# A change to a kernel

A Trainium2 kernel in Tile. Each change is traced through the code before it is run; then its result is given, and at the end why.

## The inputs

From the reference program:

~~~python
D_MODEL = 2048
BATCH = 1
SEQ = 256
DEPTH = 1
CHUNK = 64
Q_BLOCK = 128
PLE_DIM = 256
EPS = 1e-6
DN_HEADS = 8
DN_HEAD_DIM = 128
DN_WIDTH = DN_HEADS * DN_HEAD_DIM
CONV_K = 4
MLA_HEADS = 8
MLA_NOPE = 128
MLA_ROPE = 64
MLA_V = 128
KV_RANK = 512
MLA_WIDTH = MLA_HEADS * MLA_V
ROPE_BASE = 10000.0
D_FF = 4 * D_MODEL
IN_SIZES = (DN_WIDTH, DN_WIDTH, DN_WIDTH, DN_WIDTH, DN_HEADS, DN_HEADS,
            MLA_HEADS * (MLA_NOPE + MLA_ROPE), KV_RANK, MLA_ROPE, D_MODEL, D_MODEL)
D_IN = sum(IN_SIZES)
kernel_name = "hybrid_gdn_mla_parallel_block"
_drawn_inputs = setup_inputs
def setup_inputs(seed: int = 0) -> dict:
    key = jax.random.key(seed)
    ks = iter(jax.random.split(key, 40))
    f32 = jnp.float32
    def nrm(shape, fan_in):
        return jax.random.normal(next(ks), shape, f32) * (fan_in ** -0.5)
    def gain(n):
        return 1.0 + 0.02 * jax.random.normal(next(ks), (DEPTH, n), f32)
    x = jax.random.normal(next(ks), (BATCH, SEQ, D_MODEL), f32)
    p = jax.random.normal(next(ks), (DEPTH, BATCH, SEQ, PLE_DIM), f32)
    offset = jax.random.randint(next(ks), (BATCH,), 0, 4096, dtype=jnp.int32)
    positions = offset[:, None] + jnp.arange(SEQ, dtype=jnp.int32)[None, :]
    dt = jnp.exp(jax.random.uniform(next(ks), (DEPTH, DN_HEADS), f32,
                                    minval=math.log(1e-3), maxval=math.log(0.1)))
    dt_bias = dt + jnp.log(-jnp.expm1(-dt))
    a_log = jnp.log(jax.random.uniform(next(ks), (DEPTH, DN_HEADS), f32, minval=1.0, maxval=16.0))
    return {
        "x": x,
        "p": p,
        "positions": positions,
        "mix_norm": gain(D_MODEL),
        "w_in": nrm((DEPTH, D_MODEL, D_IN), D_MODEL),
        "conv_w": nrm((DEPTH, CONV_K, 3 * DN_WIDTH), CONV_K),
        "dt_bias": dt_bias,
        "a_log": a_log,
        "dn_out_norm": gain(DN_HEAD_DIM),
        "ckv_norm": gain(KV_RANK),
        "w_kv_up": nrm((DEPTH, KV_RANK, MLA_HEADS * (MLA_NOPE + MLA_V)), KV_RANK),
        "q_nope_norm": gain(MLA_NOPE),
        "q_rope_norm": gain(MLA_ROPE),
        "k_nope_norm": gain(MLA_NOPE),
        "k_rope_norm": gain(MLA_ROPE),
        "w_branch_a": nrm((DEPTH, DN_WIDTH, D_MODEL), DN_WIDTH),
        "w_branch_b": nrm((DEPTH, MLA_WIDTH, D_MODEL), MLA_WIDTH),
        "w_out": nrm((DEPTH, D_MODEL, D_MODEL), D_MODEL),
        "mlp_norm": gain(D_MODEL),
        "w_mlp_up": nrm((DEPTH, D_MODEL, D_FF), D_MODEL),
        "w_mlp_down": nrm((DEPTH, D_FF, D_MODEL), D_FF),
        "ple_norm": gain(D_MODEL),
        "w_ple_gate": nrm((DEPTH, D_MODEL, D_MODEL), D_MODEL),
        "w_ple": nrm((DEPTH, PLE_DIM, D_MODEL), PLE_DIM),
    }
def setup_inputs(seed=0):
    import zlib
    import numpy as np
    out = dict(_drawn_inputs(seed))
    spreads = {}
    factors = {'mix_norm': 4.806,
     'dn_out_norm': 21.584,
     'ckv_norm': 31.628,
     'q_nope_norm': 30.144,
     'q_rope_norm': 49.169,
     'k_nope_norm': 30.826,
     'k_rope_norm': 45.279,
     'mlp_norm': 13.577,
     'ple_norm': 200.0,
     'w_ple_gate': 23.128,
     'p': 8.0,
     'w_ple': 8.0}
    for name, (base, spread) in spreads.items():
        noise = np.random.default_rng([zlib.crc32(name.encode()), seed]).standard_normal(out[name].shape)
        drawn = base * np.exp(spread * noise) if base else spread * noise
        out[name] = __import__('jax').numpy.asarray(drawn.astype(out[name].dtype))
    for name, factor in factors.items():
        out[name] = (out[name] * factor).astype(out[name].dtype)
    return out
~~~

## The kernel

This version passes the check below. Parts that the changes do not touch are left out, as marked.

~~~python
from contextlib import ExitStack
import numpy as np
import concourse.bass as bass
import concourse.tile as tile
from concourse import mybir
from concourse._compat import with_exitstack
F32 = mybir.dt.float32
F32R = mybir.dt.float32r
I32 = mybir.dt.int32
AF = mybir.ActivationFunctionType
ALU = mybir.AluOpType
AX = mybir.AxisListType
PSUM = bass.MemoryType.PSUM
P = 128
T = 256
NT = 2
D = 2048
KD = D // P
EPS = 1e-6
# ... lines 20 to 25 left out
C_K = 1024
C_V = 2048
C_Z = 3072
C_B = 4096
C_MQ = 4112
C_CKV = 5648
C_KR = 6160
C_GA = 6224
C_GB = 8272
LEVELS = (1, 2, 4, 8, 16, 32, 64)
NPIECE = 5
# ... lines 37 to 39 left out
def _constants():
    i = np.arange(P)
    row, col = i[:, None], i[None, :]
    cols, at, n = [], {}, 0
    def put(name, a):
        nonlocal n
        a = np.broadcast_to(np.asarray(a, np.float32), (P, a.shape[-1]))
        at[name] = (n, n + a.shape[-1])
        n += a.shape[-1]
        cols.append(a)
    put("ident", np.eye(P))
    put("c_mid", ((row >= 64) & (row <= col)) * 1.0 - ((col < row) & (row < 64)) * 1.0)
    put("c_from", (row <= col) * 1.0)
    put("c_to", (row > col) * 1.0)
    put("cap", np.where(col >= row, 0.0, -BIG))
    put("blk", np.where((row < 64) & (col >= 64), -BIG, 0.0))
# ... lines 56 to 61 stand in the diff
    pieces, left = [], 1.0 / (2.0 * np.pi)
    for _ in range(NPIECE):
        c = float(_round12(left))
        pieces.append(c)
        left -= c
    put("turn", np.array(pieces)[None])
    return np.ascontiguousarray(np.concatenate(cols, axis=1), np.float32), at
CST, AT = _constants()
@with_exitstack
def hybrid_block(ctx: ExitStack, tc: tile.TileContext, a, dbg=None):
# ... lines 72 to 74 left out
    w_in = a["w_in"][0]
    cpool = ctx.enter_context(tc.tile_pool(name="cpool", bufs=1))
    wpool = ctx.enter_context(tc.tile_pool(name="wpool", bufs=1))
    lpool = ctx.enter_context(tc.tile_pool(name="lpool", bufs=1))
# ... lines 79 to 85 stand in the diff
        return psB.tile([P, 512], F32, tag="ms", name=name)
    def small(n, name, dt=F32):
        return tiny.tile([P, n], dt, tag=f"t{name}", name=name)
# ... lines 89 to 107 stand in the diff
    crow = cpool.tile([96, P], F32, name="crow")
    gcol = {}
    r0 = 0
    for name, n in rows:
        nc.gpsimd.dma_start(grow[r0 : r0 + n, :], a[name][0].rearrange("(r p) -> r p", p=P))
# ... lines 113 to 119 stand in the diff
    nc.gpsimd.dma_start(hw[:, 0:8], a["a_log"][0].partition_broadcast(P))
    nc.gpsimd.dma_start(hw[:, 8:16], a["dt_bias"][0].partition_broadcast(P))
    nc.gpsimd.dma_start(rg[:, 0, :], a["q_rope_norm"][0].partition_broadcast(P))
    nc.gpsimd.dma_start(rg[:, 1, :], a["k_rope_norm"][0].partition_broadcast(P))
    posi = cpool.tile([P, NT], I32, name="posi")
    with nc.allow_non_contiguous_dma(reason="256 positions"):
# ... lines 126 to 136 stand in the diff
    def rsqrt(src, n, mul, add, name, post=None):
        v = small(n, f"{name}v")
        nc.vector.tensor_scalar(v, src, float(mul), float(add), ALU.mult, ALU.add)
        h = small(n, f"{name}h", I32)
        nc.vector.tensor_scalar(h, v.bitcast(I32), 1, None, ALU.logical_shift_right)
        y = small(n, f"{name}y")
        nc.vector.tensor_scalar(y.bitcast(I32), h, -1.0, float(0x5F3759DF), ALU.mult, ALU.add)
        for it in range(3):
            u = small(n, f"{name}u")
            nc.vector.scalar_tensor_tensor(u, y, -0.5, y, ALU.mult, ALU.mult)
            nc.vector.tensor_tensor(u, u, v, ALU.mult)
            y2 = small(n, f"{name}y")
            nc.vector.scalar_tensor_tensor(y2, u, 1.5, y, ALU.add, ALU.mult)
            y = y2
        if post is not None:
            y2 = small(n, f"{name}y")
            nc.vector.tensor_scalar(y2, y, float(post), None, ALU.mult)
            y = y2
        return y
    def split(hi, lo, src, scale=None):
        if scale is None:
            nc.scalar.copy(hi, src)
            nc.vector.tensor_tensor(lo, src, hi.bitcast(F32), ALU.subtract)
# ... lines 160 to 166 stand in the diff
                for tb in range(NT):
                    nc.tensor.transpose(
                        tp[:, k * T + tb * P : k * T + (tb + 1) * P],
                        src[:, tb, (2 * j + k) * P : (2 * j + k + 1) * P],
                        ident,
                    )
            if scales is None:
                split(hi[:, 2 * j : 2 * j + 2, :].rearrange("p a b -> p (a b)"),
                      lo[:, 2 * j : 2 * j + 2, :].rearrange("p a b -> p (a b)"), tp)
            else:
# ... lines 177 to 190 stand in the diff
            self.tiles[n] = (hi, lo)
# ... lines 192 to 215 stand in the diff
        def load(i):
            g, k = steps[i]
            t = wpool.tile([P, 2, 512], F32, tag="raw", name=f"raw{i}", bufs=RAW_BUFS)
# ... lines 219 to 226 left out
        def cut(i):
            g, k = steps[i]
            t = raws.pop(i)[:, :, : g.n]
            hi = wpool.tile([P, 2, 512], F32R, tag="whi", name=f"whi{i}", bufs=SPLIT_BUFS)
            lo = wpool.tile([P, 2, 512], F32R, tag="wlo", name=f"wlo{i}", bufs=SPLIT_BUFS)
            split(hi[:, :, : g.n], lo[:, :, : g.n], t)
            parts[i] = (hi, lo)
# ... lines 234 to 245 stand in the diff
                if g.before:
                    g.before()
                ps = [psA.tile([P, 512], F32, tag="mm", name=f"ps{i}_{tb}") for tb in range(NT)]
# ... lines 249 to 254 stand in the diff
                        nc.tensor.matmul(
# ... lines 256 to 264 stand in the diff
    def total_rsqrt(ss, name):
        tot = small(NT, f"{name}t")
        nc.vector.tensor_reduce(tot, ss, AX.X, ALU.add)
# ... lines 268 to 285 stand in the diff
        posf = small(NT, "posf")
        nc.vector.tensor_copy(posf, posi)
        ang = small(64, "ang")
        for tb in range(NT):
            nc.vector.tensor_scalar(ang[:, tb * 32 : (tb + 1) * 32], C("inv"),
                                    posf[:, tb : tb + 1], None, ALU.mult)
        yield
        a1 = small(64, "ang1", F32R)
        nc.vector.tensor_copy(a1, ang)
        a2 = small(64, "ang2")
        nc.vector.tensor_tensor(a2, ang, a1.bitcast(F32), ALU.subtract)
        prod = mid("prod", shape=(P, 2, NPIECE, 64), tag="trig", bufs=2)
        for i, s in enumerate((a1.bitcast(F32), a2)):
            nc.vector.tensor_tensor(
                prod[:, i], s.unsqueeze(1).to_broadcast([P, NPIECE, 64]),
                C("turn").unsqueeze(2).to_broadcast([P, NPIECE, 64]), ALU.mult)
        yield
        magic = float(1.5 * 2**23)
        flat = prod.rearrange("p a b c -> p (a b c)")
        whole = mid("whole", shape=(P, 2 * NPIECE * 64), tag="trig", bufs=2)
        nc.vector.tensor_scalar(whole, flat, magic, -magic, ALU.add, ALU.add)
        nc.vector.tensor_tensor(flat, flat, whole, ALU.subtract)
        yield
        f = small(64, "turnf")
        nc.vector.tensor_reduce(f, prod.rearrange("p a b c -> p c (a b)"), AX.X, ALU.add)
        for i, off in enumerate((0.25, 0.0)):
            g_ = small(64, "turng")
# ... lines 313 to 320 left out
    def rope(dst, src, tb, nh, name):
# ... lines 322 to 330 left out
        t4 = mid(f"rt4{name}", shape=(P, nh, 32), tag="ropet", bufs=4)
        nc.vector.tensor_tensor(t3, x2, cos, ALU.mult)
        nc.vector.tensor_tensor(t4, x1, sin, ALU.mult)
        nc.vector.tensor_tensor(dst[:, :, 32:64], t3, t4, ALU.add)
# ... lines 335 to 353 stand in the diff
            nc.vector.tensor_scalar(ab[:, tb, :], ps[tb][:, 0:16], rxc[tb], None, ALU.mult)
            nc.vector.tensor_scalar(kr[:, tb, :], ps[tb][:, 16:80], rxc[tb], None, ALU.mult)
        def work():
            yield from rotary_tables()
            ss = small(NT, "krs")
            for tb in range(NT):
                squares_n(kr[:, tb, :], ss[:, tb : tb + 1], ROPE, f"kr{tb}")
            r = rsqrt(ss, NT, 1.0 / ROPE, EPS, "rkr")
            yield
            kd = mid("krd", shape=(P, NT, ROPE), tag="krd", bufs=1)
            for tb in range(NT):
                nc.vector.scalar_tensor_tensor(kr[:, tb, :], kr[:, tb, :], r[:, tb : tb + 1],
                                               rg[:, 1, :], ALU.mult, ALU.mult)
                rope(kd[:, tb, :].unsqueeze(1), kr[:, tb, :].unsqueeze(1), tb, 1, f"k{tb}")
            yield
            tp = bank("tp_kr")
# ... lines 370 to 378 stand in the diff
    def evac_mq(g, ps):
        q = big(f"mq{g}", shape=(P, NT, 2, QW))
        for tb in range(NT):
            nc.scalar.activation(q[:, tb].rearrange("p a b -> p (a b)"), ps[tb], AF.Copy, scale=rxc[tb])
        def work():
            ss = small(8, "mqs")
# ... lines 385 to 403 left out
            for tb in range(NT):
                for e in range(2):
                    nc.tensor.transpose(tn[:, e * T + tb * P : e * T + (tb + 1) * P], q[:, tb, e, 0:HD], ident)
                    nc.tensor.transpose(tr[:ROPE, e * T + tb * P : e * T + (tb + 1) * P], rot[:, tb, e, :], ident)
            mla["qn"][g] = mid(f"qnT{g}")
            nc.scalar.activation(mla["qn"][g], tn, AF.Copy, scale=gain("q_nope_norm"))
# ... lines 410 to 417 stand in the diff
        mla["v"][g] = v
        ss = small(4, "kns")
        for tb in range(NT):
# ... lines 421 to 423 left out
        def work():
            for tb in range(NT):
                for e in range(2):
                    squares_n(kn[:, tb, e, :], ss[:, 2 * tb + e : 2 * tb + e + 1], HD, f"kn{g}{tb}{e}")
            r = rsqrt(ss, 4, 1.0 / HD, EPS, "rkn")
            yield
            nc.vector.tensor_tensor(kn.rearrange("p a b c -> p (a b) c"), kn.rearrange("p a b c -> p (a b) c"),
                                    r.unsqueeze(2).to_broadcast([P, 4, HD]), ALU.mult)
            tn = bank(f"tp_kn{g}")
            for tb in range(NT):
                for e in range(2):
                    nc.tensor.transpose(tn[:, e * T + tb * P : e * T + (tb + 1) * P], kn[:, tb, e, :], ident)
# ... lines 436 to 448 stand in the diff
            for e in range(2):
# ... lines 450 to 489 stand in the diff
    gmid = cpool.tile([P, NT, NH], F32, name="gmid")
    efrom = cpool.tile([P, NT, NH], F32, name="efrom")
    eto = cpool.tile([P, NT, NH], F32, name="eto")
    def gates():
# ... lines 494 to 498 left out
        nc.vector.tensor_scalar(t[:, 0], t[:, 0], 1.0, None, ALU.add)
        nc.vector.reciprocal(beta, t[:, 0])
# ... lines 501 to 508 stand in the diff
        nc.vector.tensor_tensor(s, e, d, ALU.mult)
        nc.vector.tensor_tensor(z, s, s, ALU.mult)
# ... lines 511 to 519 left out
        ps = bank("gsum")[:, : 6 * NH].rearrange("p (b m h) -> p b m h", b=NT, m=3)
        for tb in range(NT):
# ... lines 522 to 527 left out
    gdn = [dict() for _ in range(2)]
    def evac_conv(kind, half, ps):
# ... lines 530 to 536 stand in the diff
            tp = bank(f"tp_cv{kind}{half}{pair}").rearrange("p (h t) -> p h t", h=2)
            for e in range(2):
# ... lines 539 to 541 left out
            for e in range(2):
                h = 2 * pair + e
                ct = "qkv".index(kind) * 8 + half * 4 + h
                w = lambda s: convw[:, (3 - s) * 24 + ct : (3 - s) * 24 + ct + 1]
                nc.scalar.activation(acc[:, h, :], tp[:, e, :], AF.Copy, scale=w(0))
# ... lines 547 to 554 stand in the diff
        if kind == "q":
            g["qT"] = act
# ... lines 557 to 562 stand in the diff
                    nc.tensor.matmul(ps[:, tb * 4 + h : tb * 4 + h + 1], sq[:, h, tb * P : (tb + 1) * P], ones,
                                     start=True, stop=True)
            r = rsqrt(ps[:, 0:8], 8, 1.0, EPS, f"l2{kind}", post=HD**-0.5 if kind == "q" else None)
# ... lines 566 to 569 left out
        if kind in "kv":
            tm = big(f"tm{kind}{half}", shape=(P, NT, 4, HD))
            for tb in range(NT):
                tp = bank(f"tp_tm{kind}{half}{tb}")
# ... lines 574 to 577 left out
                else:
                    nc.vector.tensor_tensor(tm[:, tb], tp.rearrange("p (h d) -> p h d", h=4),
                                            rk[:, tb].unsqueeze(2).to_broadcast([P, 4, HD]), ALU.mult)
# ... lines 581 to 587 stand in the diff
                    for tb in range(NT):
                        nc.tensor.transpose(tp[:, e * T + tb * P : e * T + (tb + 1) * P],
                                            tm[:, tb, 2 * pair + e, :], ident)
# ... lines 591 to 597 left out
    v4 = lambda t: t.rearrange("p (h d) -> p h d", h=4)
    def inverse(half, tb):
        g = gdn[half]
        kT, qT = g["kT"], g["qT"]
        ts = slice(tb * P, (tb + 1) * P)
        ps = bank(f"gr{half}{tb}")
# ... lines 604 to 608 left out
        for h in range(4):
            c = half * 4 + h
            hs = slice(h * P, (h + 1) * P)
# ... lines 612 to 616 left out
        for pair in range(2):
# ... lines 618 to 622 left out
            for e in range(2):
                h = 2 * pair + e
                c = half * 4 + h
                hs = slice(h * P, (h + 1) * P)
# ... lines 627 to 631 left out
        lv = lambda b: C(f"lv{b}").unsqueeze(1).to_broadcast([P, 4, P])
        idb = ident.unsqueeze(1).to_broadcast([P, 4, P])
        def masked(b):
# ... lines 635 to 685 stand in the diff
        g = gdn[half]
        kT, qT, k, v = g["kT"], g["qT"], g["k"], g["v"]
        o = big(f"o{half}", shape=(P, NT, 512))
        o_tm[half] = o
        state = None
        for tb in range(NT):
# ... lines 692 to 704 left out
            for h in range(4):
                hs = slice(h * P, (h + 1) * P)
                nc.tensor.matmul(ps[:, hs], g["inv_t", tb][:, hs], r[:, hs], start=True, stop=True)
# ... lines 708 to 710 left out
            rq = g["rq"][:, tb]
# ... lines 712 to 722 left out
            for h in range(4):
                hs = slice(h * P, (h + 1) * P)
# ... lines 725 to 729 left out
            if tb == 0:
# ... lines 731 to 733 left out
                for h in range(4):
                    hs = slice(h * P, (h + 1) * P)
                    nc.tensor.matmul(ps[:, hs], kd[:, hs], vn[:, hs], start=True, stop=True)
# ... lines 737 to 749 stand in the diff
            for h in range(4):
                squares_n(o[:, tb, h * P : (h + 1) * P], ss[:, 4 * tb + h : 4 * tb + h + 1], HD, f"o{half}{tb}{h}")
            yield
        r = rsqrt(ss, 8, 1.0 / HD, EPS, "ro")
        yield
        for tb in range(NT):
# ... lines 756 to 765 stand in the diff
        for tb in range(NT):
            nc.scalar.activation(s[:, tb, :], ps[tb], AF.Sigmoid, scale=rxc[tb])
        store[n] = s
    def evac_bb(n, ps):
        for tb in range(NT):
            nc.vector.tensor_tensor(yb[n][:, tb, :], ps[tb], yb[n][:, tb, :], ALU.mult)
    def evac_ba(n, ps):
# ... lines 773 to 792 stand in the diff
            nc.vector.tensor_copy(r1, total_rsqrt(ss1, "r1"))
# ... lines 794 to 848 stand in the diff
    r2c = [r2[:, tb : tb + 1] for tb in range(NT)]
    def evac_down(c, n, ps):
# ... lines 851 to 856 left out
    pT = Acts("pT", 2, per=2)
    pw = [None] * 4
    def load_p():
        t = wide("pt", shape=(P, NT, T))
        nc.sync.dma_start(t, a["p"][0][0].rearrange("(b p) d -> p b d", p=P))
        hi, lo = pT.alloc(0, wide)
        tp = bank("tp_p")
        for k in range(2):
# ... lines 865 to 870 stand in the diff
            nc.scalar.copy(t[:, tb, :], ps[tb])
        pw[n] = t
    def evac_ple(n, ps):
        s = wide(f"sg{n}", shape=(P, NT, 512))
        for tb in range(NT):
# ... lines 876 to 879 left out
    def up(c):
        for n in range(4):
            before = enter_mlp if c == 0 and n == 0 else None
# ... lines 883 to 918 left out
~~~

## The check

Each version is built for the chip and then run in the instruction-level simulator with its race detector on. The run must end, and the outputs must be finite and agree with the reference within bounds. A version can fail by a data race, a semaphore race, a deadlock, NaN or inf, wrong values, a read of memory that it has not written, or a refusal by the build. The simulator fills memory that was never written with NaN and refuses most reads of bytes that still belong to an earlier tile. Tile gives a tile its slot at its first write; tiles of one tag take their slots in the order in which the code first writes them, while other ready work may be reordered; a deadlock over slots is found when the kernel is built.

## Change 1, to the kernel above

~~~diff
--- before.py
+++ after.py
@@ -56,6 +56,11 @@
     for b in LEVELS:
         same = row // (2 * b) == col // (2 * b)
         put(f"lv{b}", same * ((row // b) % 2 == 0) * ((col // b) % 2 == 1) * 1.0)
+    for b in LEVELS[1:-1]:
+        put(f"bd{b}", (row // (2 * b) == col // (2 * b)) * 1.0)
+    for b in LEVELS[:-1]:
+        put(f"one{b}", ((row // b) % 2 == 0) * 1.0 * np.ones((1, 1)))
+        put(f"two{b}", ((row // b) % 2 == 1) * 1.0 * np.ones((1, 1)))
     half = ROPE // 2
     e = (-np.arange(half, dtype=np.float32) / np.float32(half)).astype(np.float64)
     put("inv", np.power(10000.0, e).astype(np.float32)[None])
@@ -79,7 +84,7 @@
     tiny = ctx.enter_context(tc.tile_pool(name="tiny", bufs=2))
     psA = ctx.enter_context(tc.tile_pool(name="psA", bufs=4, space=PSUM))
     psB = ctx.enter_context(tc.tile_pool(name="psB", bufs=4, space=PSUM))
-    RAW_BUFS, SPLIT_BUFS, BIG_BUFS = 6, 3, 22
+    RAW_BUFS, SPLIT_BUFS, AHEAD, BIG_BUFS = 5, 4, 3, 24
     def big(name, dt=F32, shape=(P, 1024)):
         return lpool.tile(list(shape), dt, tag="b4", name=name, bufs=BIG_BUFS)
     def bank(name):
@@ -89,19 +94,21 @@
     def dump(name, ap):
         if name in dbg:
             nc.sync.dma_start(dbg[name], ap)
-    xs = []
-    for n in range(4):
+    def load_x(n, eng):
         t = big(f"x{n}", shape=(P, NT, 512))
-        nc.sync.dma_start(t, x[:, n * 512 : (n + 1) * 512].rearrange("(b p) d -> p b d", p=P))
-        xs.append(t)
+        eng.dma_start(t, x[:, n * 512 : (n + 1) * 512].rearrange("(b p) d -> p b d", p=P))
+        return t
     cst = cpool.tile([P, CST.shape[1]], F32, name="cst")
     nc.scalar.dma_start(cst[:, :P], a["cst"][:, :P])
+    gmix = cpool.tile([KD, P], F32, name="gmix")
+    nc.scalar.dma_start(gmix, a["mix_norm"][0].rearrange("(r p) -> r p", p=P))
+    x_in = [load_x(n, nc.scalar) for n in range(4)]
     nc.gpsimd.dma_start(cst[:, P:], a["cst"][:, P:])
     def C(name):
         lo, hi = AT[name]
         return cst[:, lo:hi]
     ident = C("ident")
-    rows = (("mix_norm", 16), ("mlp_norm", 16), ("ple_norm", 16), ("ckv_norm", 4),
+    rows = (("mlp_norm", 16), ("ple_norm", 16), ("ckv_norm", 4),
             ("dn_out_norm", 1), ("q_nope_norm", 1), ("k_nope_norm", 1))
     nrows = sum(n for _, n in rows)
     grow = cpool.tile([nrows, P], F32, name="grow")
@@ -113,7 +120,8 @@
         gcol[name] = r0
         r0 += n
     nc.gpsimd.dma_start(crow, a["conv_w"][0].rearrange("k (c p) -> (k c) p", p=P))
-    gains = cpool.tile([P, nrows], F32, name="gains")
+    gains = cpool.tile([P, nrows + KD], F32, name="gains")
+    gcol["mix_norm"] = nrows
     convw = cpool.tile([P, 96], F32, name="convw")
     hw = cpool.tile([P, 16], F32, name="hw")
     rg = cpool.tile([P, 2, ROPE], F32, name="rg")
@@ -126,11 +134,16 @@
         nc.gpsimd.dma_start(posi, a["positions"][0].rearrange("(b p) -> p b", p=P))
     ones = cpool.tile([P, 1], F32, name="ones")
     nc.vector.memset(ones, 1.0)
-    tp = bank("tp_gain")
-    nc.tensor.transpose(tp[:, :nrows], grow, ident[:nrows, :nrows])
-    nc.tensor.transpose(tp[:, 64:160], crow, ident[:96, :96])
-    nc.vector.tensor_copy(gains, tp[:, :nrows])
-    nc.vector.tensor_copy(convw, tp[:, 64:160])
+    tp = bank("tp_mix")
+    nc.tensor.transpose(tp[:, :KD], gmix, ident[:KD, :KD])
+    nc.vector.tensor_copy(gains[:, nrows:], tp[:, :KD])
+    def gain_columns():
+        tp = bank("tp_gain")
+        nc.tensor.transpose(tp[:, :nrows], grow, ident[:nrows, :nrows])
+        nc.tensor.transpose(tp[:, 64:160], crow, ident[:96, :96])
+        nc.vector.tensor_copy(gains[:, :nrows], tp[:, :nrows])
+        nc.vector.tensor_copy(convw, tp[:, 64:160])
+        yield
     def gain(name, k=0):
         c = gcol[name] + k
         return gains[:, c : c + 1]
@@ -160,7 +173,7 @@
         else:
             nc.scalar.activation(hi, src, AF.Copy, scale=scale)
             nc.vector.scalar_tensor_tensor(lo, src, scale, hi.bitcast(F32), ALU.mult, ALU.subtract)
-    def to_feature_major(src, hi, lo, name, scales=None):
+    def to_feature_major(src, hi, lo, name, scales=None, done=None, k0=0):
         for j in range(src.shape[2] // (2 * P)):
             tp = bank(f"tp_{name}{j}")
             for k in range(2):
@@ -177,14 +190,17 @@
                 for k in range(2):
                     split(hi[:, 2 * j + k, :], lo[:, 2 * j + k, :], tp[:, k * T : (k + 1) * T],
                           scales[2 * j + k])
-            yield
-    def run(g):
-        for _ in g:
-            pass
+            if done is not None:
+                done.ready.update((k0 + 2 * j, k0 + 2 * j + 1))
+            yield
     class Acts:
         def __init__(self, name, nk, per=4):
             self.name, self.per = name, per
             self.tiles = [None] * (nk // per)
+            self.ready = set()
+        def fill(self, n, src, scales=None, pool=None):
+            hi, lo = self.alloc(n, pool)
+            return to_feature_major(src, hi, lo, f"{self.name}{n}", scales, self, n * self.per)
         def alloc(self, n, pool=None):
             hi = (pool or big)(f"{self.name}h{n}", F32R, (P, self.per, T))
             lo = (pool or big)(f"{self.name}l{n}", F32R, (P, self.per, T))
@@ -192,24 +208,39 @@
             return hi, lo
         def at(self, k, part, tb):
             return self.tiles[k // self.per][part][:, k % self.per, tb * P : (tb + 1) * P]
-    side = []
-    def weave(n):
-        for _ in range(n):
-            while side:
+    class Lane:
+        def __init__(self):
+            self.work, self.last = [], -9
+        def add(self, *gens):
+            self.work.extend(gens)
+        def step(self):
+            while self.work:
                 try:
-                    next(side[0])
-                    break
+                    return next(self.work[0]) is not False
                 except StopIteration:
-                    side.pop(0)
-            else:
-                return
-    def drain():
-        while side:
-            weave(1)
+                    self.work.pop(0)
+            return False
+    lanes = [Lane() for _ in range(4)]
+    L_MLA, L_CONV, L_SOLVE, L_TURN = lanes
+    GAP = 2
+    clock = [0, 0]
+    def weave(force=False):
+        clock[0] += 1
+        for i in range(len(lanes)):
+            n = (clock[1] + i) % len(lanes)
+            if (force or clock[0] - lanes[n].last >= GAP) and lanes[n].step():
+                lanes[n].last = clock[0]
+                clock[1] = n + 1
+                return True
+        return False
+    def until(cond):
+        while not cond():
+            if not weave(True):
+                raise RuntimeError("side work cannot go on")
     class Group:
-        def __init__(self, acts, w, c0, n, nk, evac, weave=0, before=None, w2=None):
+        def __init__(self, acts, w, c0, n, nk, evac, before=None, w2=None):
             self.acts, self.w, self.c0, self.n, self.nk = acts, w, c0, n, nk
-            self.evac, self.weave, self.before, self.w2 = evac, weave, before, w2
+            self.evac, self.before, self.w2 = evac, before, w2
     def stream(groups):
         steps = [(g, k) for g in groups for k in range(0, g.nk, 2)]
         raws, parts = {}, {}
@@ -234,12 +265,12 @@
         n = len(steps)
         for i in range(min(RAW_BUFS, n)):
             load(i)
-        for i in range(min(2, n)):
+        for i in range(min(AHEAD, n)):
             cut(i)
         ps = None
         for i, (g, k0) in enumerate(steps):
-            if i + 2 < n:
-                cut(i + 2)
+            if i + AHEAD < n:
+                cut(i + AHEAD)
             if i + RAW_BUFS < n:
                 load(i + RAW_BUFS)
             if k0 == 0:
@@ -249,6 +280,7 @@
             hi, lo = parts.pop(i)
             for j in range(2):
                 k = k0 + j
+                until(lambda: k in g.acts.ready)
                 for tb in range(NT):
                     o = ps[tb][:, : g.n]
                     for n_, (part, w) in enumerate(((0, hi), (0, lo), (1, hi))):
@@ -256,9 +288,11 @@
                             o, g.acts.at(k, part, tb), w[:, j, : g.n],
                             start=(k == 0 and n_ == 0), stop=(k == g.nk - 1 and n_ == 2),
                         )
+                if j == 0:
+                    weave()
             if k0 + 2 >= g.nk:
                 g.evac([p_[:, : g.n] for p_ in ps])
-            weave(g.weave)
+            weave()
     def squares(src, dst, name):
         junk = tiny.tile([P, 512], F32, tag="junk", name=f"junk_{name}", bufs=1)
         nc.scalar.activation(junk, src, AF.Square, accum_out=dst)
@@ -268,18 +302,21 @@
         return rsqrt(tot, NT, 1.0 / D, EPS, name)
     hT = Acts("hT", KD)
     ss0 = cpool.tile([P, NT, 4], F32, name="ss0")
-    for n in range(4):
-        hi, lo = hT.alloc(n)
-        run(to_feature_major(xs[n], hi, lo, f"h{n}", [gain("mix_norm", 4 * n + k) for k in range(4)]))
-    for n in range(4):
-        for tb in range(NT):
-            squares(xs[n][:, tb, :], ss0[:, tb, n : n + 1], f"x{n}{tb}")
     rx = cpool.tile([P, NT], F32, name="rx")
-    nc.vector.tensor_copy(rx, total_rsqrt(ss0, "rx"))
     rxc = [rx[:, tb : tb + 1] for tb in range(NT)]
+    def normed():
+        for n in range(4):
+            yield from hT.fill(n, x_in[n], [gain("mix_norm", 4 * n + k) for k in range(4)])
+        for n in range(4):
+            for tb in range(NT):
+                squares(x_in[n][:, tb, :], ss0[:, tb, n : n + 1], f"x{n}{tb}")
+            yield
+        nc.vector.tensor_copy(rx, total_rsqrt(ss0, "rx"))
+        yield
+    L_TURN.add(normed())
     mix = ExitStack()
     mpool = mix.enter_context(tc.tile_pool(name="mpool", bufs=1))
-    def mid(name, dt=F32, shape=(P, 512), tag="b2", bufs=18):
+    def mid(name, dt=F32, shape=(P, 512), tag="b2", bufs=16):
         return mpool.tile(list(shape), dt, tag=tag, name=name, bufs=bufs)
     trig = cpool.tile([P, 2, NT, 32], F32, name="trig")
     def rotary_tables():
@@ -335,19 +372,22 @@
     cT = Acts("cT", 4)
     krT = cpool.tile([ROPE, T], F32, name="krT")
     ab = cpool.tile([P, NT, 16], F32, name="ab")
-    mla = {"qn": [None] * 4, "qr": [None] * 4, "kn": [None] * 4, "v": [None] * 4}
+    mla = {"kr": False, "ob": 0, "qn": [None] * 4, "qr": [None] * 4, "kn": [None] * 4, "v": [None] * 4}
     def evac_ckv(ps):
         t = big("ckv", shape=(P, NT, 512))
         for tb in range(NT):
             nc.scalar.activation(t[:, tb, :], ps[tb], AF.Copy, scale=rxc[tb])
-        ss = small(NT, "ckvs")
-        for tb in range(NT):
-            squares(t[:, tb, :], ss[:, tb : tb + 1], f"ckv{tb}")
-        r = rsqrt(ss, NT, 1.0 / 512, EPS, "rckv")
-        for tb in range(NT):
-            nc.vector.tensor_scalar(t[:, tb, :], t[:, tb, :], r[:, tb : tb + 1], None, ALU.mult)
-        hi, lo = cT.alloc(0)
-        run(to_feature_major(t, hi, lo, "ckv", [gain("ckv_norm", k) for k in range(4)]))
+        def work():
+            ss = small(NT, "ckvs")
+            for tb in range(NT):
+                squares(t[:, tb, :], ss[:, tb : tb + 1], f"ckv{tb}")
+            yield
+            r = rsqrt(ss, NT, 1.0 / 512, EPS, "rckv")
+            for tb in range(NT):
+                nc.vector.tensor_scalar(t[:, tb, :], t[:, tb, :], r[:, tb : tb + 1], None, ALU.mult)
+            yield
+            yield from cT.fill(0, t, [gain("ckv_norm", k) for k in range(4)])
+        L_MLA.add(work())
     def evac_small(ps):
         kr = mid("kr", shape=(P, NT, ROPE), tag="kr", bufs=2)
         for tb in range(NT):
@@ -370,9 +410,10 @@
             for tb in range(NT):
                 nc.tensor.transpose(tp[:ROPE, tb * P : (tb + 1) * P], kd[:, tb, :], ident)
             nc.vector.tensor_copy(krT, tp[:ROPE, :T])
-            yield
-        side.append(work())
-        side.append(gates())
+            mla["kr"] = True
+            yield
+        L_MLA.add(work())
+        L_CONV.add(gates())
     def squares_n(src, dst, n, name):
         junk = tiny.tile([P, 512], F32, tag="junk", name=f"junk_{name}", bufs=1)
         nc.scalar.activation(junk[:, :n], src, AF.Square, accum_out=dst)
@@ -410,8 +451,8 @@
             mla["qr"][g] = mid(f"qrT{g}", shape=(ROPE, 512))
             nc.vector.tensor_copy(mla["qr"][g], tr[:ROPE, :])
             yield
-        side.append(work())
-    obT = Acts("obT", 8, per=2)
+        L_MLA.add(work())
+    obT = Acts("obT", 8)
     def evac_kv(g, ps):
         kn = mid(f"kn{g}", shape=(P, NT, 2, HD))
         v = mid(f"vb{g}", shape=(P, NT, 2, HD))
@@ -436,13 +477,13 @@
             mla["kn"][g] = mid(f"knT{g}")
             nc.scalar.activation(mla["kn"][g], tn, AF.Copy, scale=gain("k_nope_norm"))
             yield
+            while not mla["kr"]:
+                yield False
             yield from attention(g)
-        side.append(work())
+        L_MLA.add(work())
     def attention(g):
         qn, qr, kn, v = (mla[c][g] for c in ("qn", "qr", "kn", "v"))
-        ptA, ptB = bank(f"ptA{g}"), None
-        pt0 = mid(f"pt0{g}", shape=(P, 2, T))
-        pt1 = mid(f"pt1{g}", shape=(P, 2, P), tag="b1", bufs=2)
+        prs = []
         for qb in range(NT):
             nk = (qb + 1) * P
             sc = bank(f"sc{g}{qb}").rearrange("p (e k) -> p e k", e=2)
@@ -450,40 +491,44 @@
                 qs = slice(e * T + qb * P, e * T + (qb + 1) * P)
                 nc.tensor.matmul(sc[:, e, :nk], qn[:, qs], kn[:, e * T : e * T + nk], start=True, stop=False)
                 nc.tensor.matmul(sc[:, e, :nk], qr[:, qs], krT[:, :nk], start=False, stop=True)
-            yield
             diag = sc[:, :, qb * P : (qb + 1) * P]
             nc.vector.tensor_tensor(diag, diag, C("blk").unsqueeze(1).to_broadcast([P, 2, P]), ALU.add)
             mx = small(2, "smx")
             nc.vector.tensor_reduce(mx, sc[:, :, :nk], AX.X, ALU.max)
             nm = small(2, "snm")
             nc.vector.tensor_scalar(nm, mx, -SCALE, None, ALU.mult)
-            yield
             pr = mid(f"pr{g}{qb}", shape=(P, 2, T))
             sm = small(2, "ssm")
             for e in range(2):
                 nc.scalar.activation(pr[:, e, :nk], sc[:, e, :nk], AF.Exp, bias=nm[:, e : e + 1], scale=SCALE,
                                      accum_out=sm[:, e : e + 1])
+            prs.append(pr)
+            yield
             rs = small(2, "srs")
             nc.vector.reciprocal(rs, sm)
             for e in range(2):
                 nc.vector.tensor_scalar(pr[:, e, :nk], pr[:, e, :nk], rs[:, e : e + 1], None, ALU.mult)
             yield
-            if qb == 1:
-                ptB = bank(f"ptB{g}")
-            for e in range(2):
-                nc.tensor.transpose(ptA[:, e * T + qb * P : e * T + (qb + 1) * P], pr[:, e, 0:P], ident)
-                if qb == 1:
-                    nc.tensor.transpose(ptB[:, e * P : (e + 1) * P], pr[:, e, P:T], ident)
-            yield
-        nc.scalar.copy(pt0.rearrange("p a b -> p (a b)"), ptA)
-        nc.vector.tensor_copy(pt1.rearrange("p a b -> p (a b)"), ptB[:, :T])
+        pt0 = mid(f"pt0{g}", shape=(P, 2, T))
+        pt1 = mid(f"pt1{g}", shape=(P, 2, P), tag="b1", bufs=2)
+        pA, pB = bank(f"ptA{g}"), bank(f"ptB{g}")
+        for e in range(2):
+            for qb in range(NT):
+                nc.tensor.transpose(pA[:, e * T + qb * P : e * T + (qb + 1) * P], prs[qb][:, e, 0:P], ident)
+            nc.tensor.transpose(pB[:, e * P : (e + 1) * P], prs[1][:, e, P:T], ident)
+        nc.scalar.copy(pt0.rearrange("p a b -> p (a b)"), pA)
+        nc.vector.tensor_copy(pt1.rearrange("p a b -> p (a b)"), pB[:, :T])
         yield
         ov = bank(f"ov{g}")
         for e in range(2):
             nc.tensor.matmul(ov[:, e * T : (e + 1) * T], v[:, 0, e, :], pt0[:, e, :], start=True, stop=False)
             nc.tensor.matmul(ov[:, e * T + P : (e + 1) * T], v[:, 1, e, :], pt1[:, e, :], start=False, stop=True)
-        hi, lo = obT.alloc(g, mid)
-        split(hi.rearrange("p a b -> p (a b)"), lo.rearrange("p a b -> p (a b)"), ov)
+        if g % 2 == 0:
+            obT.alloc(g // 2)
+        hi, lo = (t[:, 2 * (g % 2) : 2 * (g % 2) + 2, :].rearrange("p a b -> p (a b)") for t in obT.tiles[g // 2])
+        split(hi, lo, ov)
+        obT.ready.update((2 * g, 2 * g + 1))
+        mla["ob"] += 1
         yield
     beta = cpool.tile([P, NT, NH], F32, name="beta")
     gate = cpool.tile([P, NT, NH], F32, name="gate")
@@ -501,8 +546,8 @@
         u, e = t[:, 1], t[:, 2]
         nc.vector.tensor_tensor(u, ab[:, :, 8:16], hb(8), ALU.add)
         nc.vector.scalar_tensor_tensor(e, u, -1.0, u, ALU.mult, ALU.min)
-        yield
         nc.scalar.activation(e, e, AF.Exp)
+        yield
         d, s, z, q = t[:, 3], t[:, 4], t[:, 5], t[:, 6]
         nc.vector.tensor_scalar(d, e, 2.0, None, ALU.add)
         nc.vector.reciprocal(d, d)
@@ -530,7 +575,7 @@
         ev = big(f"ev{kind}{half}", shape=(P, NT, 512))
         for tb in range(NT):
             nc.scalar.activation(ev[:, tb, :], ps[tb], AF.Copy, scale=rxc[tb])
-        side.append(conv(kind, half, ev))
+        L_CONV.add(conv(kind, half, ev))
     def conv(kind, half, ev):
         acc = big(f"cv{kind}{half}", shape=(P, 4, T))
         for pair in range(2):
@@ -547,8 +592,8 @@
                 for s in (1, 2, 3):
                     nc.vector.scalar_tensor_tensor(acc[:, h, s:], tp[:, e, : T - s], w(s), acc[:, h, s:],
                                                    ALU.mult, ALU.add)
-                yield
-        act = big(f"sl{kind}{half}", shape=(P, 4, T))
+            yield
+        act = acc
         nc.scalar.activation(act.rearrange("p a b -> p (a b)"), acc.rearrange("p a b -> p (a b)"), AF.Silu)
         yield
         g = gdn[half]
@@ -557,6 +602,7 @@
         if kind in "qk":
             sq = big(f"sq{kind}{half}", shape=(P, 4, T))
             nc.scalar.activation(sq.rearrange("p a b -> p (a b)"), act.rearrange("p a b -> p (a b)"), AF.Square)
+            yield
             ps = bank(f"l2{kind}{half}")
             for tb in range(NT):
                 for h in range(4):
@@ -581,7 +627,7 @@
                 yield
             g[kind] = tm
         if kind == "k":
-            kT = big(f"kT{half}", shape=(P, 4, T))
+            kT = act
             for pair in range(2):
                 tp = bank(f"tp_kT{half}{pair}")
                 for e in range(2):
@@ -635,51 +681,65 @@
             n = mid(f"n{half}{tb}_{b}")
             nc.vector.tensor_tensor(v4(n), v4(at), lv(b), ALU.mult)
             return n
+        def packed(name, b):
+            return mid(f"{name}{half}{tb}_{b}", shape=(P, 4, b), tag=name, bufs=2)
         inv_t = mid(f"e{half}{tb}_1")
         n = masked(1)
         nc.vector.tensor_tensor(v4(inv_t), idb, v4(n), ALU.subtract)
         yield
-        inv = None
-        for b in LEVELS[1:]:
-            tp = bank(f"ti{half}{tb}_{b}")
-            if inv is None:
-                inv = mid(f"d{half}{tb}_1")
+        cols = None
+        for b in LEVELS[:-1]:
+            ps = bank(f"tx{half}{tb}_{b}")[:, : 4 * b].rearrange("p (h c) -> p h c", h=4)
+            for h in range(4):
+                nc.tensor.matmul(ps[:, h, :], n[:, h * P : (h + 1) * P], ones if cols is None else cols[:, h, :],
+                                 start=True, stop=True)
+            if b > 1:
+                xx = packed("xx", b)
+                nc.scalar.copy(xx, ps)
+                yield
+                ps = bank(f"td{half}{tb}_{b}")[:, : 4 * b].rearrange("p (h c) -> p h c", h=4)
                 for h in range(4):
-                    hs = slice(h * P, (h + 1) * P)
-                    nc.tensor.transpose(tp[:, hs], inv_t[:, hs], ident)
-                nc.scalar.copy(inv, tp)
-                yield
-                tp = bank(f"tx{half}{tb}_{b}")
-            n = masked(b)
-            for h in range(4):
-                hs = slice(h * P, (h + 1) * P)
-                nc.tensor.matmul(tp[:, hs], n[:, hs], inv[:, hs], start=True, stop=True)
-            xx = mid(f"xx{half}{tb}_{b}")
-            nc.scalar.copy(xx, tp)
-            yield
-            tp = bank(f"td{half}{tb}_{b}")
-            if b != LEVELS[-1]:
+                    nc.tensor.matmul(ps[:, h, :], inv_t[:, h * P : (h + 1) * P], xx[:, h, :], start=True, stop=True)
+            cols2 = packed("cols", 2 * b)
+            if cols is None:
+                one = C("one1").unsqueeze(1).to_broadcast([P, 4, 1])
+                two = C("two1").unsqueeze(1).to_broadcast([P, 4, 1])
+                nc.vector.scalar_tensor_tensor(cols2[:, :, 0:1], ps, -1.0, one, ALU.mult, ALU.add)
+                nc.vector.tensor_copy(cols2[:, :, 1:2], two)
+            else:
+                nc.vector.scalar_tensor_tensor(cols2[:, :, 0:b], cols, C(f"one{b}"), ps, ALU.mult, ALU.subtract)
+                nc.vector.tensor_scalar(cols2[:, :, b : 2 * b], cols, C(f"two{b}"), None, ALU.mult)
+                nb = P // (2 * b)
+                full = mid(f"d{half}{tb}_{b}")
                 for h in range(4):
-                    hs = slice(h * P, (h + 1) * P)
-                    nc.tensor.matmul(tp[:, hs], inv_t[:, hs], xx[:, hs], start=True, stop=True)
-                inv2 = mid(f"d{half}{tb}_{b}")
-                nc.vector.tensor_tensor(inv2, inv, tp, ALU.subtract)
+                    nc.vector.tensor_tensor(
+                        full[:, h * P : (h + 1) * P].rearrange("p (n c) -> p n c", n=nb),
+                        cols2[:, h, :].unsqueeze(1).to_broadcast([P, nb, 2 * b]),
+                        C(f"bd{b}").rearrange("p (n c) -> p n c", n=nb), ALU.mult)
+                n = masked(2 * b)
                 yield
                 tp = bank(f"te{half}{tb}_{b}")
                 for h in range(4):
                     hs = slice(h * P, (h + 1) * P)
-                    nc.tensor.transpose(tp[:, hs], inv2[:, hs], ident)
-                inv_t2 = mid(f"e{half}{tb}_{b}")
-                nc.scalar.copy(inv_t2, tp)
-                inv = inv2
-            else:
-                for h in range(4):
-                    hs = slice(h * P, (h + 1) * P)
-                    nc.tensor.matmul(tp[:, hs], xx[:, hs], inv_t[:, hs], start=True, stop=True)
-                inv_t2 = mid(f"e{half}{tb}_{b}")
-                nc.vector.tensor_tensor(inv_t2, inv_t, tp, ALU.subtract)
-            inv_t = inv_t2
-            yield
+                    nc.tensor.transpose(tp[:, hs], full[:, hs], ident)
+                inv_t = mid(f"e{half}{tb}_{b}")
+                nc.scalar.copy(inv_t, tp)
+            if b == 1:
+                n = masked(2)
+            cols = cols2
+            yield
+        b = LEVELS[-1]
+        ps = bank(f"tx{half}{tb}_{b}")[:, : 4 * b].rearrange("p (h c) -> p h c", h=4)
+        for h in range(4):
+            nc.tensor.matmul(ps[:, h, :], n[:, h * P : (h + 1) * P], cols[:, h, 0:b], start=True, stop=True)
+        xx = packed("xx", b)
+        nc.scalar.copy(xx, ps)
+        yield
+        ps = bank(f"td{half}{tb}_{b}")[:b, : 4 * b].rearrange("p (h c) -> p h c", h=4)
+        for h in range(4):
+            nc.tensor.matmul(ps[:, h, :], xx[:, h, :], inv_t[:, h * P + b : (h + 1) * P], start=True, stop=True)
+        nc.vector.tensor_scalar(v4(inv_t)[:b, :, b:], ps, -1.0, None, ALU.mult)
+        yield
         g["inv_t", tb] = inv_t
     o_tm = [None, None]
     def recur(half):
@@ -737,13 +797,16 @@
                 state = mid(f"st{half}")
                 nc.scalar.copy(state, ps)
                 yield
-    oaT = Acts("oaT", 8, per=2)
+        g["done"] = True
+    oaT = Acts("oaT", 8)
     def evac_z(half, ps):
         z = big(f"z{half}", shape=(P, NT, 512))
         for tb in range(NT):
             nc.scalar.activation(z[:, tb, :], ps[tb], AF.Silu, scale=rxc[tb])
-        side.append(gated(half, z))
+        L_SOLVE.add(gated(half, z))
     def gated(half, z):
+        while not gdn[half].get("done"):
+            yield False
         o = o_tm[half]
         ss = small(8, "os")
         for tb in range(NT):
@@ -756,10 +819,7 @@
             nc.vector.tensor_tensor(v4(o[:, tb, :]), v4(o[:, tb, :]), per_head(r[:, 4 * tb : 4 * tb + 4]), ALU.mult)
             nc.vector.tensor_tensor(o[:, tb, :], o[:, tb, :], z[:, tb, :], ALU.mult)
             yield
-        for j in range(2):
-            hi, lo = oaT.alloc(2 * half + j, mid)
-            yield from to_feature_major(o[:, :, 2 * j * P : (2 * j + 2) * P], hi, lo, f"oa{half}{j}",
-                                        [gain("dn_out_norm")] * 2)
+        yield from oaT.fill(half, o, [gain("dn_out_norm")] * 4)
     yb, ga, yT = [None] * 4, [None] * 4, Acts("yT", KD)
     def evac_gate(store, name, n, ps):
         s = big(f"{name}{n}", shape=(P, NT, 512))
@@ -773,20 +833,22 @@
         for tb in range(NT):
             nc.vector.tensor_tensor(ga[n][:, tb, :], ps[tb], ga[n][:, tb, :], ALU.mult)
             nc.vector.tensor_tensor(yb[n][:, tb, :], yb[n][:, tb, :], ga[n][:, tb, :], ALU.add)
-        hi, lo = yT.alloc(n)
-        run(to_feature_major(yb[n], hi, lo, f"y{n}"))
+        L_TURN.add(yT.fill(n, yb[n]))
     nT = Acts("nT", KD)
     ss1 = cpool.tile([P, NT, 4], F32, name="ss1")
     r1 = cpool.tile([P, NT], F32, name="r1")
     r1c = [r1[:, tb : tb + 1] for tb in range(NT)]
+    xs = [None] * 4
+    def reload_x():
+        for n in range(4):
+            xs[n] = load_x(n, nc.sync)
     def residual(n, ps, acts, ss, name, norm):
         for tb in range(NT):
             nc.vector.tensor_tensor(xs[n][:, tb, :], ps[tb], xs[n][:, tb, :], ALU.add)
             if acts is not None:
                 squares(xs[n][:, tb, :], ss[:, tb, n : n + 1], f"{name}{n}{tb}")
         if acts is not None:
-            hi, lo = acts.alloc(n)
-            run(to_feature_major(xs[n], hi, lo, f"{name}{n}", [gain(norm, 4 * n + k) for k in range(4)]))
+            L_TURN.add(acts.fill(n, xs[n], [gain(norm, 4 * n + k) for k in range(4)]))
     def evac_wo(n, ps):
         residual(n, ps, nT, ss1, "n", "mlp_norm")
         if n == 3:
@@ -794,55 +856,53 @@
     part = lambda f, *args: (lambda ps: f(*args, ps))
     wa, wb, wo = a["w_branch_a"][0], a["w_branch_b"][0], a["w_out"][0]
     wkv = a["w_kv_up"][0]
-    def chain(*gens):
-        for g in gens:
-            yield from g
     def solve(half):
+        while mla["ob"] < 4 or not all(c in gdn[half] for c in ("qT", "kT", "k", "v", "rq")):
+            yield False
         yield from inverse(half, 0)
         yield from inverse(half, 1)
         yield from recur(half)
     def evac_v(half, ps):
         evac_conv("v", half, ps)
-        side.append(solve(half))
-    W = 3
+        L_SOLVE.add(solve(half))
     groups = [
         Group(hT, w_in, C_CKV, 512, KD, evac_ckv),
         Group(hT, w_in, C_B, 80, KD, evac_small, w2=[(w_in, C_B, 16), (w_in, C_KR, 64)]),
     ]
     for g in range(4):
-        groups.append(Group(hT, w_in, C_MQ + 384 * g, 384, KD, part(evac_mq, g), W))
-    for g in range(4):
-        groups.append(Group(cT, wkv, 512 * g, 512, 4, part(evac_kv, g), W, before=drain if g == 0 else None))
+        groups.append(Group(hT, w_in, C_MQ + 384 * g, 384, KD, part(evac_mq, g)))
+        groups.append(Group(cT, wkv, 512 * g, 512, 4, part(evac_kv, g)))
     for half in range(2):
-        groups.append(Group(hT, w_in, C_K + 512 * half, 512, KD, part(evac_conv, "k", half), W))
-        groups.append(Group(hT, w_in, 512 * half, 512, KD, part(evac_conv, "q", half), W))
-        groups.append(Group(hT, w_in, C_V + 512 * half, 512, KD, part(evac_v, half), W))
+        groups.append(Group(hT, w_in, C_K + 512 * half, 512, KD, part(evac_conv, "k", half)))
+        groups.append(Group(hT, w_in, 512 * half, 512, KD, part(evac_conv, "q", half)))
+        groups.append(Group(hT, w_in, C_V + 512 * half, 512, KD, part(evac_v, half)))
     for n in range(4):
-        groups.append(Group(hT, w_in, C_GB + 512 * n, 512, KD, part(evac_gate, yb, "gb", n), W))
+        groups.append(Group(hT, w_in, C_GB + 512 * n, 512, KD, part(evac_gate, yb, "gb", n)))
     for n in range(4):
-        groups.append(Group(obT, wb, 512 * n, 512, 8, part(evac_bb, n), W))
+        groups.append(Group(obT, wb, 512 * n, 512, 8, part(evac_bb, n)))
     for half in range(2):
-        groups.append(Group(hT, w_in, C_Z + 512 * half, 512, KD, part(evac_z, half), W))
+        groups.append(Group(hT, w_in, C_Z + 512 * half, 512, KD, part(evac_z, half)))
     for n in range(4):
-        groups.append(Group(hT, w_in, C_GA + 512 * n, 512, KD, part(evac_gate, ga, "ga", n), W))
-        groups.append(Group(oaT, wa, 512 * n, 512, 8, part(evac_ba, n), W, before=drain if n == 0 else None))
+        groups.append(Group(hT, w_in, C_GA + 512 * n, 512, KD, part(evac_gate, ga, "ga", n)))
     for n in range(4):
-        groups.append(Group(yT, wo, 512 * n, 512, KD, part(evac_wo, n)))
+        groups.append(Group(oaT, wa, 512 * n, 512, 8, part(evac_ba, n)))
+    for n in range(4):
+        groups.append(Group(yT, wo, 512 * n, 512, KD, part(evac_wo, n), before=reload_x if n == 0 else None))
     wu, wd, wg, wp = a["w_mlp_up"][0], a["w_mlp_down"][0], a["w_ple_gate"][0], a["w_ple"][0]
     state = {}
     def enter_mlp():
         mix.close()
         state["pool"] = ctx.enter_context(tc.tile_pool(name="upool", bufs=1))
     def wide(name, dt=F32, shape=(P, 1024)):
-        return state["pool"].tile(list(shape), dt, tag="u4", name=name, bufs=13)
+        return state["pool"].tile(list(shape), dt, tag="u4", name=name, bufs=11)
     uT = [Acts(f"uT{c}", KD) for c in range(4)]
+    L_MLA.add(gain_columns())
     def evac_up(c, n, ps):
         r = wide(f"r{c}{n}", shape=(P, NT, 512))
         for tb in range(NT):
             nc.scalar.activation(r[:, tb, :], ps[tb], AF.Relu, scale=r1c[tb])
             nc.vector.tensor_tensor(r[:, tb, :], r[:, tb, :], r[:, tb, :], ALU.mult)
-        hi, lo = uT[c].alloc(n, wide)
-        run(to_feature_major(r, hi, lo, f"u{c}{n}"))
+        L_TURN.add(uT[c].fill(n, r, None, wide if c % 2 else None))
     gT = Acts("gT", KD)
     ss2 = cpool.tile([P, NT, 4], F32, name="ss2")
     r2 = cpool.tile([P, NT], F32, name="r2")
@@ -865,6 +925,7 @@
             for tb in range(NT):
                 nc.tensor.transpose(tp[:, k * T + tb * P : k * T + (tb + 1) * P], t[:, tb, k * P : (k + 1) * P], ident)
         split(hi.rearrange("p a b -> p (a b)"), lo.rearrange("p a b -> p (a b)"), tp)
+        pT.ready.update((0, 1))
     def evac_pw(n, ps):
         t = wide(f"pw{n}", shape=(P, NT, 512))
         for tb in range(NT):
~~~

### Trace

1. Hunks in order:
   - Constants `bd2..bd32`, `one1..one32` and `two1..two32` are added.
   - `RAW_BUFS` goes 6 to 5, `SPLIT_BUFS` 3 to 4, `AHEAD` is 3, `BIG_BUFS` 22 to 24.
   - x is loaded on the scalar queue into `x_in`. A tile `gmix` is added, `gains` keeps its 55 columns (now `nrows + KD`), and the other gain columns move into the generator `gain_columns`.
   - `Acts` gets `ready` and `fill`. `side`, `drain` and `run` become four `Lane`s with `weave` and `until`.
   - `stream` cuts three ahead and calls `until` and `weave`.
   - The hT fill, the squares of x and the write of `rx` move into the generator `normed`.
   - The ckv work, attention, conv, inverse, gated, residual and up work move to lanes. obT and oaT move to tag `b4`.
   - Groups are reordered, x is reloaded, tag `u4` goes 13 to 11, and `pT.ready` is set.

2. Constants. `put` broadcasts `[P,1]` for `one{b}` and `two{b}` and `[P,128]` for `bd{b}`. Uses are `one1..one32`, `two1..two32` and `bd2..bd32`, and each name is put. `LEVELS[1:-1]` is 2..32 and `LEVELS[:-1]` is 1..32. Every name that is used exists.

3. Gains. `nrows` becomes 39. `gcol["mix_norm"] = nrows`, so those columns are 39..54 of a 55-wide `gains`. The write `gains[:, nrows:]` takes 16 columns from `tp[:, :KD]`, as program text before any generator runs. The other columns come from `gain_columns`, put on `L_MLA` before the later MLA work; the lane runs in list order, and the first forced weave starts it (step 6). In `gain_columns` the transpose output is 39 columns and crow's is at 64..159, all inside one 512-column bank. Closed.

4. Staging. Steps 0..4 are loaded and 0..2 cut. At i=0 `cut(3)` pops raw 3, then `load(5)` takes a fifth-slot rotation of tag `raw`. With four split slots, steps 0..3 are held while step 0 is being multiplied, and cut 4 comes after step 0's matmuls. No first write waits on a later reader.

5. `rx` is the moved write to test. Before, `nc.vector.tensor_copy(rx, total_rsqrt(ss0, "rx"))` stood in straight-line text ahead of every group. Now it is the last part of `normed`. Its yields are counted: `hT.fill` yields once per pair of k, `src.shape[2] // (2 * P)` = 512/256 = 2 per tile, so 8 for four tiles; then four yields for the squares; the `rx` write is in the 13th step. The first reader is `evac_ckv`, with `scale=rxc[tb]`. Question: are 13 steps of `L_TURN` taken before it is called?

6. The scheduler by hand; `clock` starts `[0, 0]`, every `last` is -9.
   - i=0, k=0: `until` calls `weave(True)`. Clock 1, n=0: `L_MLA` runs `gain_columns`, last=1. k=0 is still not ready. Clock 2: lanes 1 and 2 are empty, `L_TURN` takes its step 1, ready {0,1}, last=2.
   - After j=0, `weave()`: clock 3. `L_MLA` may go (3-1=2) but its generator ends, so it gives False. `L_TURN` has 3-2=1 < `GAP`.
   - k=1 is ready. Last `weave()` of i=0: clock 4, 4-2=2, step 2, ready {2,3}.
   - i=1: clock 5 refused, clock 6 gives step 3, ready {4,5}.
   - i=3 (middle): k=6 and 7 were made ready at clock 8; clock 9 refused, clock 10 gives step 5, ready {8,9}.
   - i=6: k=12 and 13 are ready; clock 15 refused, clock 16 gives step 8, ready {14,15}.
   - i=7, k0=14: k=14 and 15 are ready, so `until` forces nothing. After j=0: clock 17, 17-16=1, refused.

7. Then `if k0 + 2 >= g.nk:` is 16 >= 16, so `g.evac(...)` is called before the last `weave()` of that trip. `L_TURN` has taken 8 steps of 13: hT is complete, no square of x has been issued, `ss0` is unwritten, and `rx` has no writer in the text so far. `evac_ckv` issues `nc.scalar.activation(t[:, tb, :], ps[tb], AF.Copy, scale=rxc[tb])` at once; only the later part of it sits in `work()`.

8. Could something else run the lane or write `rx`? `until` tests only `k in g.acts.ready`, and the first group has no `before`. The `normed` generator is the only printed writer of `rx`. The left-out tail of the kernel is unchanged by the diff, and `drain` and `run` are gone. The printed body of `stream` is whole around the loop. Could Tile reorder the read behind the later write? It orders accesses from the order in which they are traced; a read traced first is at most followed by the write. So the scale operand comes from a tile with no earlier write. The ACTIVATE computes `func(scale * in + bias)`, as the Trainium skill's ScalarE page states, so this operand enters every value of `ckv`.

9. Is it dependent on timing? No. The counts are Python at build time, the same on every schedule. `evac_small` comes eight steps later. From clock 18 on, steps 9 to 13 need at most five runs of `L_TURN`, each two ticks apart unless another lane is chosen first, so `rx` may be ready for the second group. The first group cannot be.

10. Other moved reads, briefly. `r1` is written in `evac_wo` at n == 3 in straight text, before `evac_up`. krT is guarded by `mla["kr"]`, `o_tm` by `done`, and `obT` by `ready`. Attention's `obT.alloc(g // 2)` is done at even g, and lane order puts g=0 before g=1.

11. conv writes its Silu in place (`act = acc`), full-shape and element for element. `kT = act` is overwritten after the transposes to `tm`; the dependency is on the same tile and so is tracked. In inverse, the last level writes `v4(inv_t)[:b, :, b:]` from a PSUM slice on partitions 0..63, both starting at partition 0. Each matmul output is at most 4*64 columns. `pT.ready.update((0, 1))` serves the hand-filled pT.

12. Space: tag `b4` grows by 2*4 KiB, split by 8 KiB, raw falls by 4 KiB, `b2` falls by 2*2 KiB, and `xx` and `cols` add about 4 KiB. The pool totals cannot be formed from the printed lines, so this stays open and small.

13. Weighing. The read of `rx` in `evac_ckv` before any write is certain and is reached at the first evacuation. The forecast is a read of never-written memory. The NaN with which the simulator fills such bytes would be the same fault seen one step later.

Verdict before the run: it reads memory that it has not written, or goes out of bounds (chance of passing: 4 in 100).

### Result

The version was refused by the build.

~~~text
ValueError: Not enough space for pool "mpool" with 48.125 kb per partition, max_allocated=0 in MemoryType.SB. There was 37.09375 kb per partition left
  Pool allocated at kernel.py:318
  line 977, in kernel: hybrid_block(tc, aps)
~~~

## Trying a fix

Pool `mpool` asks 48.125 KiB; 37.09375 remain, so 11.03125 are missing. Step 12 left this open. Before its opening the change adds 8 KiB for tag `b4` and 8 for `whi` and `wlo`, takes 4 from `raw`, and adds about 3 for the `bd` masks and `gmix`; `mpool` itself stays level. A repair must free 11.03125 KiB outside it, which also admits `u4`'s 44. Staging gives way: `SPLIT_BUFS` and `RAW_BUFS` at 3 free 16. `b4` gets one back: hT 8, obT 4, two halves of qT, kT, k, v 8, yb 4 and one `o` can make 25 live tiles. Steps 5 to 9 found the unwritten `rx`; `evac_ckv` must force `normed` onward first.

~~~diff
--- before.py
+++ after.py
@@ -85,5 +85,5 @@
     psA = ctx.enter_context(tc.tile_pool(name="psA", bufs=4, space=PSUM))
     psB = ctx.enter_context(tc.tile_pool(name="psB", bufs=4, space=PSUM))
-    RAW_BUFS, SPLIT_BUFS, AHEAD, BIG_BUFS = 5, 4, 3, 24
+    RAW_BUFS, SPLIT_BUFS, AHEAD, BIG_BUFS = 3, 3, 2, 25
     def big(name, dt=F32, shape=(P, 1024)):
         return lpool.tile(list(shape), dt, tag="b4", name=name, bufs=BIG_BUFS)
@@ -313,4 +313,5 @@
             yield
         nc.vector.tensor_copy(rx, total_rsqrt(ss0, "rx"))
+        hT.ready.add("rx")
         yield
     L_TURN.add(normed())
@@ -375,4 +376,5 @@
     mla = {"kr": False, "ob": 0, "qn": [None] * 4, "qr": [None] * 4, "kn": [None] * 4, "v": [None] * 4}
     def evac_ckv(ps):
+        until(lambda: "rx" in hT.ready)
         t = big("ckv", shape=(P, NT, 512))
         for tb in range(NT):
~~~

Net 12 KiB is freed, leaving 49.09375 for the 48.125 of `mpool` and the 44 of `u4`. Two steps are cut ahead with three split slots, and trip i loads raw i+3 after cutting i+2, so staging cannot block itself. `evac_ckv` now forces the five missing steps of `normed`. The remaining risk is a slot deadlock in `b2`, `u4` or `b4`, whose lives depend partly on left-out lines and yields. Chance of passing: 66 in 100.

The patched version passed the check.

The run confirms that the version builds and agrees with the reference; it was not run on a chip. The patch cures the space fault and the unwritten `rx`, and gives up the third cut ahead and two raw slots. "A repair must free 11.03125 KiB outside it" is too strong: bytes freed inside `mpool` count too, though `u4` needs 6.90625 outside. The 25th `b4` slot guesses at left-out lines; no run tested 24.

## Why change 1 failed

A pool's whole size must fit in what the pools still open leave; that rule is in the message. The Trainium skill's SBUF page gives about 208 KiB usable per partition. Before the change no slot count was at fault: by the sum of the printed changes the earlier kernel had about 4.02 KiB to spare when `mpool` opened, and the growth outside it, about 15.05 KiB, used that up.

On a chip. The build refuses this version, so no program exists and nothing reaches a chip.

The trace in hindsight. Step 12 went wrong: "The pool totals cannot be formed from the printed lines, so this stays open and small." The growth could be formed, and it was not small; the step also left out the 2,608 bytes of constants and the 512 of `gmix`.

A lower bound was available. `b4`, split and raw take 96 + 32 + 20 = 148 KiB. The printed `mpool` tags without `ropet` take 44.5, `cst` 9.19, `junk` 2, the printed `cpool` tiles about 4.7 and the five printed 64-column `tiny` tags 2.5. Together that is about 210.9 KiB against 208.

Steps 5 to 8 hold where they decide: 8 of 13 steps precede `evac_ckv`, so `rx` is read before its writer. No run reached that read, because the refusal comes first, and step 13's "is reached at the first evacuation" overlooked the build. The patched version does not have the fault: it adds `until(lambda: "rx" in hT.ready)`.

To carry over. When a change raises buffer counts or adds constant columns, add up the net bytes per partition over the SBUF pools that are open at the same time, and compare a lower bound from the printed tiles with about 208 KiB. Do this before ranking run-time faults, since pool space is checked while the kernel is built.
